# A change to a kernel

A Trainium2 kernel in raw Bass. Each change is traced through the code before it is run; then its result is given, and at the end why.

## The inputs

From the reference program:

~~~python
D_MODEL = 1024
BATCH = 1
SEQ = 1024
DEPTH = 1
DEC_BATCH = 8
DEC_SEQ = 8
PAST_LEN = 1024
PAGE_SIZE = 128
D_MIX = D_MODEL
H_DIFF = 4
QK_HEAD_DIM = D_MIX // 16
V_HEAD_DIM = 2 * QK_HEAD_DIM
DIFF_WIDTH = H_DIFF * V_HEAD_DIM
A_GROUPS = 4
A_WIDTH = D_MIX - DIFF_WIDTH
A_GROUP_DIM = A_WIDTH // A_GROUPS
CHUNK = 128
Q_COLS = H_DIFF * 2 * QK_HEAD_DIM
K_COLS = Q_COLS
V_COLS = DIFF_WIDTH
IN_COLS = Q_COLS + K_COLS + V_COLS + 2 * A_WIDTH
D_FF = 11 * D_MODEL // 4
CONV_W = 3
REL_BUCKETS = 32
REL_MAX_EXACT = REL_BUCKETS // 2
REL_MAX_DIST = 128
Q_BLOCK = 128
NORM_EPS = 1e-6
SUBLN_EPS = 1e-5
NEG_INF = -1e30
kernel_name = "hymba_diffattn_chunkmlp_convffn_step"
_drawn_inputs = setup_inputs
def setup_inputs(seed: int = 0) -> dict:
    key = jax.random.key(seed)
    ks = jax.random.split(key, 32)
    f = jnp.float32
    n_pages = PAST_LEN // PAGE_SIZE
    n_pool = (DEC_BATCH * n_pages * 5) // 4
    def nrm(k, shape, scale=1.0):
        return jax.random.normal(k, shape, f) * scale
    def gain(k, shape):
        return 1.0 + 0.05 * jax.random.normal(k, shape, f)
    page_table = jax.random.permutation(ks[5], n_pool)[:DEC_BATCH * n_pages]
    page_table = page_table.reshape(DEC_BATCH, n_pages).astype(jnp.int32)
    return {
        "x_prompt": nrm(ks[0], (BATCH, SEQ, D_MODEL)),
        "x_sample": nrm(ks[1], (DEC_BATCH, DEC_SEQ, D_MODEL)),
        "cache_k": nrm(ks[2], (DEPTH, n_pool, PAGE_SIZE, H_DIFF, 2 * QK_HEAD_DIM)),
        "cache_v": nrm(ks[3], (DEPTH, n_pool, PAGE_SIZE, H_DIFF, V_HEAD_DIM)),
        "state_conv": nrm(ks[4], (DEPTH, DEC_BATCH, CONV_W - 1, 2 * D_FF)),
        "page_table": page_table,
        "rel_bias": nrm(ks[6], (REL_BUCKETS, H_DIFF), 0.5),
        "norm_mix_pre": gain(ks[7], (DEPTH, D_MODEL)),
        "norm_mix_post": gain(ks[8], (DEPTH, D_MODEL)),
        "norm_ffn_pre": gain(ks[9], (DEPTH, D_MODEL)),
        "norm_ffn_post": gain(ks[10], (DEPTH, D_MODEL)),
        "w_in": nrm(ks[11], (DEPTH, D_MODEL, IN_COLS), D_MODEL ** -0.5),
        "lambda_q1": nrm(ks[12], (DEPTH, QK_HEAD_DIM), 0.1),
        "lambda_k1": nrm(ks[13], (DEPTH, QK_HEAD_DIM), 0.1),
        "lambda_q2": nrm(ks[14], (DEPTH, QK_HEAD_DIM), 0.1),
        "lambda_k2": nrm(ks[15], (DEPTH, QK_HEAD_DIM), 0.1),
        "subln_gain": gain(ks[16], (DEPTH, V_HEAD_DIM)),
        "sgu_ln_gain": gain(ks[17], (DEPTH, A_WIDTH)),
        "sgu_ln_bias": nrm(ks[18], (DEPTH, A_WIDTH), 0.02),
        "w_spatial": nrm(ks[19], (DEPTH, A_GROUPS, CHUNK, CHUNK), CHUNK ** -0.5),
        "b_spatial": 1.0 + nrm(ks[20], (DEPTH, A_GROUPS, CHUNK), 0.02),
        "w_out": nrm(ks[21], (DEPTH, D_MIX, D_MODEL), D_MIX ** -0.5),
        "w_up": nrm(ks[22], (DEPTH, D_MODEL, 2 * D_FF), D_MODEL ** -0.5),
        "conv_w": nrm(ks[23], (DEPTH, CONV_W, 2 * D_FF), CONV_W ** -0.5),
        "conv_b": nrm(ks[24], (DEPTH, 2 * D_FF), 0.02),
        "w_down": nrm(ks[25], (DEPTH, D_FF, D_MODEL), D_FF ** -0.5),
    }
def setup_inputs(seed=0):
    import zlib
    import numpy as np
    out = dict(_drawn_inputs(seed))
    spreads = {}
    factors = {'lambda_q2': 64.0,
     'sgu_ln_bias': 2.993,
     'b_spatial': 15.268,
     'conv_b': 3.468,
     'lambda_q1': 4.275,
     'subln_gain': 5.384}
    for name, (base, spread) in spreads.items():
        noise = np.random.default_rng([zlib.crc32(name.encode()), seed]).standard_normal(out[name].shape)
        drawn = base * np.exp(spread * noise) if base else spread * noise
        out[name] = __import__('jax').numpy.asarray(drawn.astype(out[name].dtype))
    for name, factor in factors.items():
        out[name] = (out[name] * factor).astype(out[name].dtype)
    return out
~~~

## The kernel

This version passes the check below. Parts that the changes do not touch are left out, as marked.

~~~python
import math
from contextlib import ExitStack
import numpy as np
import concourse.bass as bass
from concourse import mybir
ALU = mybir.AluOpType
ACT = mybir.ActivationFunctionType
AX = mybir.AxisListType
F32 = mybir.dt.float32
F32R = mybir.dt.float32r
I32 = mybir.dt.int32
P = 128
D = 1024
KD = D // P
SEQ = 1024
QB = SEQ // P
NB, DS = 8, 8
NS = NB * DS
NTOK = NS + SEQ
CW = 364
NPAD = 3 * CW
STEPS = SEQ // P + 1
H, DH, DV = 4, 64, 128
# ... lines 24 to 26 left out
AW = 512
# ... lines 28 to 46 left out
def bucket_lines():
    dist = 2 * P - 1 - np.arange(LINE)
    table = np.zeros((BUCKETS + 1, LINE), np.float32)
    for x, d in enumerate(dist):
# ... lines 51 to 63 left out
def build(nc, x_prompt, x_sample, cache_k, cache_v, state_conv, page_table, rel_bias,
# ... lines 65 to 72 left out
def _program(ctx, nc, x_prompt, x_sample, cache_k, cache_v, state_conv, page_table, rel_bias,
# ... lines 74 to 79 left out
    def at(name, offset, shape, dt=F32):
        return nc.alloc_sbuf_tensor_at(name, shape, dt, offset=BASE + offset)
    class Region:
        def __init__(self, start, end):
            self.at, self.end = start, end
        def put(self, name, shape, dt=F32):
            t = at(name, self.at, shape, dt)
            self.at += (int(np.prod(shape[1:])) * 4 + 31) // 32 * 32
            assert self.at <= self.end, (name, self.at, self.end)
            return t
    TOP = 212800
    ACT_BYTES = KD * NPAD * 4
    act_hi = at("act_hi", 0, [P, KD, NPAD], F32R)
    act_lo = at("act_lo", ACT_BYTES, [P, KD, NPAD], F32R)
    keep = Region(2 * ACT_BYTES, 2 * ACT_BYTES + 14000)
    ident = keep.put("ident", [P, P])
    far_min = keep.put("far_min", [P, 4, 2])
    pages = keep.put("pages", [1, NB * NPAGE], I32)
    keep.put("spare", [P, P - 8 - NB * NPAGE])
    gain = keep.put("gain", [P, D])
    sub_gain = keep.put("sub_gain", [P, DV])
    small = keep.put("small", [P, 256])
# ... lines 102 to 121 left out
    stat = keep.put("stat", [P, 128])
# ... lines 123 to 128 left out
    smp_nmax = stat[:, 60:64]
    smp_sum = stat[:, 64:68]
    smp_recip = stat[:, 68:72]
    smp_coef = stat[:, 72:76]
    s_ssq = stat[:, 80:88]
    s_mean = stat[:, 88:96]
    s_rstd = stat[:, 96:104]
    ssq2 = small[:, 180:189]
    rstd2 = small[:, 190:199]
    mean_sq2 = small[:, 200:209]
    ssq3 = small[:, 210:219]
    rstd3 = small[:, 220:229]
    mean_sq3 = small[:, 230:239]
    SCRATCH = keep.at
    scratch = keep.put("scratch", [P, 512])
# ... lines 144 to 151 stand in the diff
    proj = Region(R0, TOP)
    qT = proj.put("qT", [P, H, NTOK])
    kT = proj.put("kT", [P, H, NTOK])
    R1 = proj.at
# ... lines 156 to 161 stand in the diff
    w_hi = proj.put("w_hi", [P, 2, KD, GC], F32R)
    w_lo = proj.put("w_lo", [P, 2, KD, GC], F32R)
    norm = Region(R0, R1)
    x_in = norm.put("x_in", [P, 3, D])
    x_nrm = norm.put("x_nrm", [P, 2, D])
    junk = norm.put("junk", [P, D])
    ws_nat = norm.put("ws_nat", [P, AG, P])
    ws_bd = norm.put("ws_bd", [NS, AG, NS])
    gate = Region(proj.at, TOP)
    wsT = gate.put("wsT", [P, AG, P])
    wbT = gate.put("wbT", [NS, AG, NS])
    bs = gate.put("bs", [P, AG, P])
    bs_smp = gate.put("bs_smp", [P, AG, NB, DS])
    ln_g = gate.put("ln_g", [P, AW])
    ln_b = gate.put("ln_b", [P, AW])
    g_sum = gate.put("g_sum", [P, 2, AG, P])
    k_rows = gate.put("k_rows", [P, 2, AW])
    early = Region(R1, R2)
    rel_sb = early.put("rel_sb", [BUCKETS, H])
    rel_rep = early.put("rel_rep", [P, H, P])
    lines_sb = early.put("lines_sb", [P, LINE])
    line_out = early.put("line_out", [P, H, LINE])
    lam_in = early.put("lam_in", [P, 4, DH])
    lam_prod = early.put("lam_prod", [P, 2, DH])
    toeplitz = nc.dram_tensor("toeplitz", [H, P, LINE], F32)
    res = at("res", 0, [P, KD, NPAD])
    lo_place = Region(ACT_BYTES, 2 * ACT_BYTES)
    kt_a, kt_b, kt_mid = (lo_place.put(n, [P, 2, 4, 2, H, 32]) for n in ("kt_a", "kt_b", "kt_mid"))
    prob0 = lo_place.put("prob0", [P, 2, SEQ])
    s_prob0_late = lo_place.put("s_prob0_late", [P, 512])
    s_prob0 = at("s_prob0", 2 * ACT_BYTES + 1024, [P, 512])
    BIAS = TOP - 3 * H * 2 * P * 4
    bias = Region(BIAS, TOP)
    qp = bias.put("qp", [P, NB, H, 32])
    bias_sb = bias.put("bias_sb", [P, H, 4 * P])
    vpage0 = at("vpage0", R1, [P, NPAGE, 512])
    att = Region(R2, BIAS)
    kt_first = att.put("kt_first", [P, 2, 4, 2, H, 32])
    prob1 = att.put("prob1", [P, SEQ])
    AT_SB = att.at
    at_sb = att.put("at_sb", [P, 2, SEQ])
    o_nrm = att.put("o_nrm", [P, QB, DV])
    V1 = att.at
    vpage1 = att.put("vpage1", [P, NPAGE, 512])
    s_at = att.put("s_at", [P, NPAGE, NS])
    c_mat = att.put("c_mat", [P, 3, NS])
    own = att.put("own", [P, NB // 2, NS])
# ... lines 209 to 215 stand in the diff
    HEAD = NTOK * 4
    wo_place = [R0 + 4 * D * k for k in range(3)] + [R0 + H * HEAD + 4 * D * k for k in range(3)] + [R0 + 12 * D, R0 + H * HEAD + 12 * D]
    wo_raw = [at(f"wo_raw{k}", a, [P, D]) for k, a in enumerate(wo_place)]
    wo_lo = [at(f"wo_lo{k}", a, [P, D], F32R) for k, a in enumerate(wo_place)]
    gain_post = at("gain_post", BIAS + 4 * D, [P, D])
    gain2 = at("gain2", BIAS + 8 * D, [P, D])
    assert 12 * D <= 3 * HEAD and 16 * D <= H * HEAD
    prj = Region(R2 - STEPS * AW * 4, V1)
    wo_hi = prj.put("wo_hi", [P, KD, D], F32R)
    x_res = prj.put("x_res", [P, 2, D])
    prj = Region(R1, R2 - STEPS * AW * 4)
    y_nrm = prj.put("y_nrm", [P, 2, D])
    x_mid = prj.put("x_mid", [P, 2, D])
    s_sq = at("s_sq", S_SQ, [P, 512])
    prj = Region(V1, BIAS + 4 * D)
    x2_nrm = prj.put("x2_nrm", [P, 2, D])
    junk2 = prj.put("junk2", [P, D])
    KEEP_STATES = prj.at
# ... lines 234 to 236 left out
    conv_place = Region(prj.at, TOP)
    ffn = Region(R0, KEEP_STATES)
# ... lines 239 to 246 left out
    WU_AT = R2 - STEPS * AW * 4
# ... lines 248 to 252 left out
    h_sb = [ffn.put("h_gate", [P, NPAD]), at("h_up", SCRATCH, [P, NPAD])]
    g_hi = ffn.put("g_hi", [P, 2, NS + NTOK], F32R)
    g_lo = ffn.put("g_lo", [P, 2, SEQ], F32R)
    RAW_END = conv_place.at
    conv = conv_place.put("conv", [P, 2, NTOK])
    cp_nat = at("cp_nat", RAW_END + 4 * NTOK, [2 * JF, 2, P])
    G_HI, G_LO = 4 * (NS + NTOK), 4 * SEQ
    g2_hi = [at("g2_hi0", RAW_END - G_HI - G_LO, [P, NS + NTOK], F32R), at("g2_hi1", 0, [P, NS + NTOK], F32R)]
    g2_lo = [at("g2_lo0", RAW_END - G_LO, [P, SEQ], F32R), at("g2_lo1", G_HI, [P, SEQ], F32R)]
    wd2_hi = [at(f"wd2_hi{e}", WU_AT + 4 * D * e, [P, D], F32R) for e in range(2)]
    wd2_lo = [at(f"wd2_lo{e}", WU_AT + 4 * D * (2 + e), [P, D], F32R) for e in range(2)]
    PS = ctx.enter_context(nc.psum_tensor("PS", [P, 8, 512], F32))
    def sem(name):
        return ctx.enter_context(nc.semaphore(name))
# ... lines 267 to 271 left out
    slot_loaded = [sem(f"slot_loaded{i}") for i in range(3)]
# ... lines 273 to 285 left out
    job_ready = sem("job_ready")
# ... lines 287 to 301 left out
    gate_mul = sem("gate_mul")
    gated_kept = sem("gated_kept")
    sgu_stored = sem("sgu_stored")
# ... lines 305 to 320 left out
    turn_ready = sem("turn_ready")
# ... lines 322 to 335 left out
    GROUPS = [("va", 0), ("va", 1), ("u", 0), ("u", 1), ("k", 0), ("k", 1), ("q", 0), ("q", 1), ("v", 0), ("v", 1)]
    W_COL = {"va": AC, "u": UC, "k": KC, "q": QC, "v": VC}
    CHUNKS = [slice(CW * c, CW * (c + 1)) for c in range(3)]
    KEPT = [slice(CW * c, min(CW * (c + 1), NTOK)) for c in range(3)]
# ... lines 340 to 342 left out
    for g, (kind, half) in enumerate(GROUPS):
# ... lines 344 to 369 left out
    first_of = {}
    for n, job in enumerate(jobs):
        first_of.setdefault(job[1], n)
    last_k_took = max(took[n][1] for n, job in enumerate(jobs) if job[0] == "k")
    last_gate = max(n for n, job in enumerate(jobs) if job[0] == "gate")
    n_u_done = max(took[n][1] for n, job in enumerate(jobs) if job[0] == "u")
    NSTEP = H * QB
    OB = 4
    def width(i):
        return i % QB + 1 if i // QB < H - 1 else QB - i % QB
    def turns(i):
        return (width(i) + 3) // 4
    def turns_before(i):
        return sum(turns(j) for j in range(i))
# ... lines 384 to 395 left out
    JOINED = (QB, 2 * QB)
    PARTED = (4, QB + 4, 2 * QB + 4)
    def bank_user(i, b):
        return last_user(i - 1 if i - 1 in JOINED else i, b)
    def late_exponent(i):
        return i % 4 == 3 and i < 2 * QB + 4
    def wides_before(i):
        return sum(wide_step(j) for j in range(i))
    def score_from(i):
        return P if width(i) == 5 or i - 1 in JOINED else 512 if second_bank(i) else 0
    def score_cols(i, m):
        return PS[:, 2 * m:2 * m + 2, :].rearrange("p a b -> p (a b)")[:, score_from(i):score_from(i) + P * width(i)]
    def out_bank(i):
        return {NSTEP - 2: 1, NSTEP - 1: 2}.get(i, 6)
# ... lines 410 to 416 stand in the diff
    at_taken = sem("at_taken")
    sqk_ready = sem("sqk_ready")
    qp_ready = sem("qp_ready")
    pv_zero = sem("pv_zero")
    oscore_ready = sem("oscore_ready")
    own_biased = sem("own_biased")
    omax_ready = sem("omax_ready")
    oprob_ready = sem("oprob_ready")
    orows_ready = sem("orows_ready")
    oscaled_ready = sem("oscaled_ready")
    oturn_ready = sem("oturn_ready")
    wo_loaded = [sem(f"wo_loaded{i}") for i in range(2)]
    sscore_ready = sem("sscore_ready")
    smax_ready = sem("smax_ready")
# ... lines 431 to 440 left out
    ahead_ready = sem("ahead_ready")
# ... lines 442 to 489 left out
    cs_kept = sem("cs_kept")
    cs_stored = sem("cs_stored")
    fout_ready = sem("fout_ready")
    y_stored = sem("y_stored")
    OUT_BASE = 16 * len(GROUPS)
    UP_BASE = OUT_BASE
    def unit(u):
        return u // 4, u // 2 % 2, u % 2
    def page_index(u, p):
        pr, c, b2 = unit(u)
        return NPAGE * (2 * pr + b2) + 4 * c + p
    SMP_BANK, AT_BANK, PV_BANK, OWN_BANK = 7, 1, 3, 6
    OWN_AT = 2 * DV
    SMP_STEP = [9, 17, 28]
# ... lines 504 to 517 stand in the diff
            ring.append(("out", (i - 7) // OB))
            ring_taken.append((ot_taken, (i - 7) // OB + 1))
        if i >= 1:
            for t in range(turns_before(i - 1), turns_before(i)):
                ring.append(("turn", t))
                ring_taken.append((at_taken, t + 1))
    TILES = [7, 6, 5, 4, 3, 2, 1, 0, 8]
    WO_SPLIT = [3, 5, 4, 2, 1, 6, 7, 0]
    FIRST_K = [5, 4, 3, 2, 1, 6, 7, 0]
    PIECES = [slice(4, 6), slice(0, 4), slice(6, KD)]
    PIECE_OF = [1, 1, 1, 1, 0, 0, 2, 2]
    def ready_split(t, piece=0):
        return piece + 1 if t == 0 else t + 3
    LAST_TURNS = {("turn", turns_before(NSTEP - 2)): 1, ("turn", turns_before(NSTEP - 1)): 0}
    def ring_bank(kind, n):
        return LAST_TURNS.get((kind, n), 4 + ring.index((kind, n)) % 2)
# ... lines 534 to 544 left out
    x_next, next_gained = at("x_next", ACT_BYTES, [P, D]), at("next_gained", ACT_BYTES + 4 * D, [P, D])
# ... lines 546 to 562 left out
    def load_smp_bias(eng):
        eng.wait_ge(line_stored, 16)
        eng.wait_ge(const_ready, 5)
        for b2 in range(2):
            for h in range(H):
                for m in range(2):
                    r = 32 * h + 16 * b2 + 8 * m
                    base = h * P * LINE + P - 1
                    eng.dma_start(smp_bias[r:r + 8, 0:P], bass.AP(toeplitz, base, [[LINE - 1, 8], [1, P]])).then_inc(sbias_loaded, 16)
                    c = P + DS * (6 + b2)
                    eng.dma_start(smp_bias[r:r + 8, c:c + DS],
                                  bass.AP(toeplitz, base + P, [[LINE - 1, 8], [1, DS]])).then_inc(sbias_loaded, 16)
    def state_rows(states, q, n):
        return states[0].rearrange("b r (j c) -> j (b r) c", c=P)[8 * q:8 * q + n]
    def load_w(sp, p):
        kind, half = GROUPS[p // 2]
# ... lines 579 to 581 left out
    def act_split_w(act, g, halves=(0, 1)):
        for p in [2 * g + a for a in halves]:
            act.wait_ge(w_loaded[p % 2], 16 * (p // 2 + 1))
            if g >= 2:
                act.wait_ge(job_ready, first_of[g - 1])
# ... lines 587 to 594 left out
    def _(sp):
        for s in range(STEPS):
            if s >= 3:
                sp.wait_ge(nrm_ready, s - 2)
            sp.dma_start(x_in[0:rows(s), s % 3, :], x_tiles[s]).then_inc(slot_loaded[s % 3], 16)
# ... lines 600 to 604 left out
            if s == 2:
                sp.dma_start(pages[:], page_table.rearrange("b n -> (b n)").rearrange("(a n) -> a n", a=1)).then_inc(setup_loaded, 16)
                for i, lam in enumerate((lambda_q1, lambda_q2, lambda_k1, lambda_k2)):
                    sp.dma_start(lam_in[:, i, :], lam[0:1, :].to_broadcast([P, DH])).then_inc(setup_loaded, 16)
                sp.dma_start(sub_gain[:], subln_gain[0:1, :].to_broadcast([P, DV])).then_inc(setup_loaded, 16)
            if s == 4:
                for p in range(2, 4):
                    sp.wait_ge(w_lo_ready, p - 1)
                    load_w(sp, p)
            if s == 5:
                sp.dma_start(ws_nat[:], w_spatial[0].rearrange("g t s -> t g s")).then_inc(gate_loaded, 16)
                sp.wait_ge(const_ready, 6)
                for b in range(NB):
                    o = slice(DS * b, DS * (b + 1))
                    sp.dma_start(ws_bd[o, :, o], w_spatial[0, :, 0:DS, 0:DS].rearrange("g t s -> t g s")).then_inc(gate_loaded, 16)
                sp.dma_start(bs[:], b_spatial[0:1].to_broadcast([P, AG, P])).then_inc(gate_loaded, 16)
                sp.dma_start(ln_g[:], sgu_ln_gain[0:1, :].to_broadcast([P, AW])).then_inc(gate_loaded, 16)
                sp.dma_start(ln_b[:], sgu_ln_bias[0:1, :].to_broadcast([P, AW])).then_inc(gate_loaded, 16)
# ... lines 623 to 636 stand in the diff
            load_w(sp, p)
            if p % 2 == 1 and p // 2 - 2 < len(PAIR_SETS):
                for n in PAIR_SETS[p // 2 - 2]:
                    load_pair(n)
        load_smp_bias(sp)
        sp.dma_start(select_sb[:], select[:, :]).then_inc(sel_loaded, 16)
        sp.dma_start(gain_col, subln_gain.rearrange("a d -> d a")).then_inc(sel_loaded, 16)
        sp.wait_ge(gate_mul, STEPS)
        for i in range(2):
            sp.wait_ge(krow_stored[i], 16 * ((STEPS + 1 - i) // 2))
# ... lines 647 to 655 stand in the diff
                dst = kt[u][32 * j:32 * j + 32].rearrange("a n i p h t -> a (n i) (p h t)")
                sp.dma_start(dst, src).then_inc(kt_loaded[kt_place(u)], 16)
        def load_values(b):
            if b >= 2:
# ... lines 660 to 665 stand in the diff
        def load_w_out(ks):
# ... lines 667 to 674 stand in the diff
            if half == 1:
# ... lines 676 to 682 stand in the diff
            load_values(2 * pr)
            load_keys(4 * pr + 4)
            load_values(2 * pr + 1)
            load_keys(4 * pr + 5)
        sp.wait_ge(score_ready, 2 * QB * (H - 1))
        load_w_out(range(3))
        load_keys(2 * NB - 2)
        load_w_out(range(3, 6))
        load_keys(2 * NB - 1)
        load_values(NB - 2)
        sp.wait_ge(score_ready, 2 * NSTEP)
        load_w_out(range(6, KD))
        load_values(NB - 1)
        sp.wait_ge(nmax_ready, 2 * NSTEP)
        sp.dma_start(gain_post[:], norm_mix_post[0:1, :].to_broadcast([P, D])).then_inc(gain_loaded, 16)
# ... lines 698 to 728 left out
        def load_ffn(i, first, last):
            for t in range(2 if first else 0, 4):
                sp.wait_ge(wu_lo_ready, 4 * i + t - 1)
                c0 = (t % 2) * FF + P * (t // 2) + 2 * P * i
                src = w_up[0, :, bass.ds(c0, P)].rearrange("(k p) c -> p k c", p=P)
                sp.dma_start(wu_raw[:, t % 2], src).then_inc(w_loaded[t % 2], 16)
            for e in range(2):
                if not first:
                    sp.wait_ge(wd_lo_ready, 2 * i + e - 1)
                sp.dma_start(wd_raw[:, e, :], w_down[0, bass.ds(2 * P * i + P * e, P), :]).then_inc(wd_loaded[e], 16)
# ... lines 739 to 749 left out
        for j, q in enumerate(STATES_FIRST):
# ... lines 751 to 753 left out
        for j, q in enumerate(STATES_LAST):
# ... lines 755 to 764 left out
    def _(act):
        def take_job(n):
            kind, g, half, f, c = jobs[n]
            act.wait_ge(job_ready, n + 1)
            if kind == "va":
                nc.scalar.activation(va[0:rows(c), c, GC * half:GC * half + GC], PS[0:rows(c), bank_of[n], 0:GC],
                                     ACT.Gelu_apprx_tanh).then_inc(act_took, 1)
            elif kind == "u":
                act.wait_ge(line_stored, 16)
                act.wait_ge(lam_step, 3)
                w = KEPT[c].stop - KEPT[c].start
                nc.scalar.activation(uT[:, 2 * half + f, KEPT[c]], PS[:, bank_of[n], 0:w],
                                     ACT.Gelu_apprx_tanh).then_inc(act_took, 1)
            else:
                if c >= 2:
                    act.wait_ge(krow_stored[c % 2], 16 * (c // 2))
                nc.scalar.copy(k_rows[0:rows(c), c % 2, :], PS[0:rows(c), bank_of[n], :]).then_inc(act_took, 1)
                act.wait_ge(act_took, took[n][1])
                act.dma_start(k_out[c], k_rows[0:rows(c), c % 2, :]).then_inc(krow_stored[c % 2], 16)
# ... lines 784 to 790 stand in the diff
                src = PS[:, (2 * s + h) % 4, :].rearrange("p (k t) -> p k t", k=4)[:, :, 0:rows(s)]
                nc.scalar.copy(act_hi[:, 4 * h:4 * h + 4, cols(s)], src).then_inc(xt_hi_ready, 1)
        act.dma_start(rel_sb[:], rel_bias[:, :]).then_inc(line_loaded, 16)
        act.wait_ge(const_ready, 1)
        act.dma_start(lines_sb[0:BUCKETS + 1, :], lines[:, :]).then_inc(line_loaded, 16)
        act.wait_ge(const_ready, 4)
        nc.scalar.activation(stat[:, 104:105], neg_half, ACT.Square)
        for s in range(STEPS):
            act.wait_ge(slot_loaded[s % 3], 16 * (s // 3 + 1))
            if s >= 1:
                act.wait_ge(ssq_ready, s)
            nc.scalar.activation(junk[0:rows(s), :], x_in[0:rows(s), s % 3, :], ACT.Square,
                                 accum_out=ssq[0:rows(s), s:s + 1]).then_inc(ssq_ready, 1)
            if s >= 2:
                xt_hi(s - 1)
# ... lines 806 to 813 left out
                act_split_w(act, 1)
            if s == 4:
                act.wait_ge(line_taken, H)
                act.dma_start(bass.AP(toeplitz, 0, [[LINE, P], [P * LINE, H], [1, LINE]]), line_out[:]).then_inc(line_stored, 16)
        xt_hi(STEPS - 1)
        act.wait_ge(ws_turned, 1)
        nc.scalar.copy(wsT[:], PS[:, 2, :].rearrange("p (g t) -> p g t", g=AG)).then_inc(ws_taken, 1)
        act.wait_ge(ws_turned, 2)
        nc.scalar.copy(wbT[:], PS[0:NS, 3, 0:AG * NS].rearrange("p (g t) -> p g t", g=AG)).then_inc(ws_taken, 1)
        for n in range(STEPS - 3, STEPS):
            take_job(n)
        split = 1
        for n, (kind, g, half, f, c) in enumerate(jobs):
            if g > split - 1 and g + 1 < len(GROUPS) and g + 1 > split:
                split = g + 1
# ... lines 829 to 838 stand in the diff
        nc.scalar.activation(lam_exp, lam_sum, ACT.Exp).then_inc(lam_exp_ready, 1)
        def exponent(i, m):
            act.wait_ge(nmax_ready, 2 * i + m + 1)
            if m == 0 and i >= 2:
                act.wait_ge(turn_ready, turns_before(i - 1))
            if m == 1 and i >= 1:
                act.wait_ge(mix_ready, i)
            w = P * width(i)
            dst = prob0[:, i % 2, 0:w] if m == 0 else prob1[:, 0:w]
            nc.scalar.activation(dst, score_cols(i, m), ACT.Exp, scale=-1.0, bias=nmax[:, i % 4, m:m + 1],
                                 accum_out=prob_sum[:, i % 4, m:m + 1]).then_inc(prob_ready, 1)
        def take_turned(i):
            for t in range(turns(i)):
                at_turn = turns_before(i) + t
                act.wait_ge(turn_ready, at_turn + 1)
# ... lines 854 to 892 left out
        def split_ahead(t, piece=0):
            if t == 0 and piece == 0:
                act.wait_ge(gated_kept, AG)
                act.wait_ge(sscore_ready, 2 * (2 * NB - 2) + 2)
                act.wait_ge(turn_ready, turns_before(NSTEP - 3))
            if t == 0 and piece == 1:
                act.wait_ge(sscore_ready, 4 * NB)
# ... lines 900 to 915 left out
        def split_w_out(k):
# ... lines 917 to 921 left out
            elif k < 6:
                act.wait_ge(sscore_ready, 2)
# ... lines 924 to 927 left out
        act.wait_ge(job_ready, len(jobs))
        exponent(0, 0)
        exponent(0, 1)
        for i in range(NSTEP):
# ... lines 932 to 955 left out
            if i in SMP_STEP:
                smp_take(SMP_STEP.index(i))
# ... lines 958 to 1089 left out
        for j, q in enumerate(STATES_FIRST):
# ... lines 1091 to 1099 left out
        for t, pos in enumerate(NORM_POS[:STEPS - 1]):
# ... lines 1101 to 1111 left out
        for p, (bank, cs) in enumerate(LAST_PIECES):
# ... lines 1113 to 1115 left out
        for j, q in enumerate(STATES_LAST):
# ... lines 1117 to 1121 left out
        for p, (bank, cs) in enumerate(LAST_PIECES):
# ... lines 1123 to 1126 left out
    def _(pool):
# ... lines 1128 to 1137 left out
        def root(src, dst, i, n, scale, eps, done_sem):
            nc.gpsimd.tensor_scalar(mean_sq[0:n, i:i + 1], src, scale, eps, ALU.mult, ALU.add).then_inc(pool_step, 1)
            own_step(pool, pool_step)
            nc.gpsimd.tensor_tensor(dst, mean_sq[0:n, i:i + 1], neg_half[0:n], ALU.pow).then_inc(done_sem, 1)
# ... lines 1142 to 1148 left out
        for i, w in enumerate((wsT, wbT)):
# ... lines 1150 to 1162 left out
        pool.dma_start(sgu_v_sample[0].rearrange("b t c -> (b t) c"), va[0:NS, STEPS - 1, :]).then_inc(sgu_stored, 16)
        pool.wait_ge(sgu_stored, 16)
        pool.wait_ge(gate_mul, STEPS)
# ... lines 1166 to 1169 left out
        pool.wait_ge(job_ready, len(jobs))
# ... lines 1171 to 1180 left out
        pool.wait_ge(sscore_ready, 4 * NB)
        pool.wait_ge(turn_ready, turns_before(NSTEP))
        nc.gpsimd.memset(act_lo[:, :, NTOK:].bitcast(F32), 0.0).then_inc(pad_zero, 1)
        def root2(src, mean, dst, t, src_sem, n, done_sem):
# ... lines 1185 to 1188 left out
            nc.gpsimd.tensor_tensor(dst[0:r, c], mean[0:r, c], neg_half[0:r], ALU.pow).then_inc(done_sem, 1)
# ... lines 1190 to 1201 left out
        def ffn_pool(i, first, last):
# ... lines 1203 to 1206 left out
            nc.gpsimd.tensor_copy(cwi[:], cw[:, :, :, bass.ds(2 * i, 2)]).then_inc(cwi_ready, 1)
            for half in range(2):
                nc.gpsimd.tensor_copy(hsw[:, half, :, :, 0:2], stT[:, bass.ds(JF * half + 2 * i, 2)]).then_inc(hsp_ready, 1)
# ... lines 1210 to 1212 left out
        def keep_states(i):
            for half in range(2):
                nc.gpsimd.tensor_copy(stT[:, bass.ds(JF * half + 2 * i, 2)], hsw[:, half, :, :, DS:]).then_inc(cs_kept, 1)
                nc.gpsimd.tensor_copy(cpT[:, bass.ds(JF * half + 2 * i, 2)], cpw[:, half]).then_inc(cs_kept, 1)
# ... lines 1217 to 1225 left out
        for t, pos in enumerate(NORM_POS[:STEPS - 1]):
# ... lines 1227 to 1243 left out
    def _(dve):
        def bias_tables():
# ... lines 1246 to 1248 left out
            for h in range(H):
# ... lines 1250 to 1287 left out
                dve_split_w(dve, 0, (1,))
            if s == 1:
                take_line(2)
            if s == 2:
                take_line(3)
                lam_tables()
            if s == 8:
                dve_split_w(dve, 1)
        xt_lo(STEPS - 1)
        split = 1
        def layer_stats(s):
            r = rows(s)
            dve.wait_ge(act_took, STEPS + s + 1)
            nc.vector.bn_stats(ln_stats[0:r, 8 * s:8 * s + 6], va[0:r, s, :]).then_inc(dve_step, 1)
            own_step(dve, dve_step)
# ... lines 1303 to 1313 stand in the diff
            dve.wait_ge(ln_rstd_ready, s + 1)
            nc.vector.tensor_scalar(va[0:r, s, :], va[0:r, s, :], ln_mv[0:r, s, 0:1], ln_rstd[0:r, s:s + 1],
                                    ALU.subtract, ALU.mult).then_inc(vc_ready, 1)
        def far_max(i, m):
            dve.wait_ge(first_ready, 2 * wides_before(i) + m + 1)
            nc.vector.tensor_reduce(far_min[:, i % 4, m:m + 1], score_cols(i, m)[:, 0:edge(i)], AX.X, ALU.min).then_inc(far_ready, 1)
        def near_max(i, m):
            h, w = i // QB, P * width(i)
            dve.wait_ge(score_ready, 2 * (i + 1 if i in JOINED else i) + m + 1)
            if wide_step(i):
                dve.wait_ge(far_ready, 2 * wides_before(i) + m + 1)
            c = edge(i) if wide_step(i) else 0
            near = score_cols(i, m)[:, c:w]
            nc.vector.tensor_tensor_reduce(near, near, bias_sb[:, h, 4 * P - (w - c):4 * P], 1.0,
                                           far_min[:, i % 4, m:m + 1] if wide_step(i) else -NEG, ALU.add, ALU.min,
# ... lines 1329 to 1347 left out
        def place_queries():
            dve.wait_ge(qp_zero, 1)
            dve.wait_ge(sqk_ready, 2)
            for b2 in range(2):
                for m in range(2):
                    d = slice(DH * m, DH * m + DH)
                    dst = qp[d].rearrange("p (r b) h c -> p r b h c", b=2)[:, :, b2, :, 16 * b2 + DS * m:16 * b2 + DS * m + DS]
                    src = sq[d].rearrange("p h (r b q) -> p r b h q", b=2, q=DS)[:, :, b2]
                    nc.vector.tensor_copy(dst, src).then_inc(qp_ready, 1)
# ... lines 1357 to 1366 left out
        def smp_softmax(pr, c):
            dve.wait_ge(sscore_ready, 8 * pr + 4 * c + 4)
# ... lines 1369 to 1421 left out
        def split_w_out(k):
            dve.wait_ge(wo_hi_ready, WO_SPLIT.index(k) + 1)
# ... lines 1424 to 1427 left out
            dve.wait_ge(lam_step, 4)
            nc.vector.tensor_tensor(neg_lam, lam_dif, lam_exp[:, 0:1], ALU.subtract).then_inc(lam_ready, 1)
            place_queries()
            dve.wait_ge(sel_loaded, 32)
            dve.wait_ge(lam_ready, 1)
            nc.vector.scalar_tensor_tensor(row_coef, select_sb[:, 65:66], neg_lam, select_sb[:, 64:65],
                                           ALU.mult, ALU.add).then_inc(rowcoef_step, 1)
            nc.vector.tensor_scalar(gain_col, gain_col, 1.0 - LAM_INIT, None, ALU.mult).then_inc(rowcoef_step, 1)
            dve.wait_ge(bias_loaded, 16)
            dve.wait_ge(bias_zero, 1)
            for i in range(2):
                for m in range(2):
                    near_max(i, m)
        for n, (kind, g, half, f, c) in enumerate(jobs):
# ... lines 1442 to 1457 stand in the diff
            if kind in ("q", "k"):
                w = KEPT[c].stop - KEPT[c].start
                dst = (qT if kind == "q" else kT)[:, 2 * half + f, KEPT[c]]
                if kind == "q":
                    nc.vector.tensor_scalar(dst, PS[:, bank_of[n], 0:w], -DH ** -0.5, None, ALU.mult).then_inc(dve_took, 1)
                else:
                    nc.vector.tensor_copy(dst, PS[:, bank_of[n], 0:w]).then_inc(dve_took, 1)
            elif kind == "gate":
                s, w = c, rows(c)
                b_of = bs[:] if s < STEPS - 1 else bs_smp[:].rearrange("p g b t -> p g (b t)")
                if s == 0:
                    dve.wait_ge(act_took, n_u_done)
                    dve.wait_ge(gate_loaded, 16 * (4 + NB))
                    dve.wait_ge(bs_ready, NB)
                if s >= 2:
                    dve.wait_ge(gate_mul, s - 1)
                ps = PS[:, bank_of[n], :].rearrange("p (g t) -> p g t", g=AG)[:, :, 0:w]
                nc.vector.tensor_tensor(g_sum[:, s % 2, :, 0:w], ps, b_of, ALU.add).then_inc(dve_took, 1)
                dve.wait_ge(dve_took, took[n][1])
                nc.vector.tensor_tensor(uT[:, :, cols(s)], g_sum[:, s % 2, :, 0:w], uT[:, :, cols(s)],
                                        ALU.mult).then_inc(gate_mul, 1)
            else:
                r = rows(c)
                vh = slice(GC * half, GC * half + GC)
                if c == 0 and half == 0:
                    dve.wait_ge(job_ready, last_gate + 1)
                    dve.wait_ge(sgu_stored, 16)
                nc.vector.tensor_copy(v_all[0:r, c, vh], PS[0:r, bank_of[n], 0:GC]).then_inc(dve_took, 1)
# ... lines 1486 to 1492 stand in the diff
                if wide_step(i):
                    far_max(i, 0)
                    far_max(i, 1)
                else:
                    near_max(i, 0)
            if i == 3:
                out_norm(i - 3)
            if i >= 1:
                mix(i - 1)
            if i == 1:
                own_max()
            if i in ZERO_STEP and i >= 28:
                zero_values()
            if i == NSTEP - 3:
# ... lines 1507 to 1526 left out
            if i - 1 in SMP_STEP:
                take_rows(SMP_STEP.index(i - 1))
# ... lines 1529 to 1548 left out
        def x2_lo(t):
            for h in range(2):
                dve.wait_ge(xt_hi_ready, 2 * STEPS + 2 * t + h + 1)
                src = PS[:, turn_bank(t, h), :].rearrange("p (k t) -> p k t", k=4)[:, :, 0:rows(t)]
                dst = cols(TILES[t])
                nc.vector.tensor_tensor(act_lo[:, 4 * h:4 * h + 4, dst], src, act_hi[:, 4 * h:4 * h + 4, dst].bitcast(F32),
# ... lines 1555 to 1559 left out
        for t in range(STEPS):
# ... lines 1561 to 1593 left out
            if t == 2:
                for g in range(2):
                    dve.wait_ge(oturn_ready, g + 1)
                    src = PS[:, 1 + g, :].rearrange("p (b h c) -> p h b c", b=4, h=H)[:, :, :, 0:DS]
                    dst = res[:, 0:H, 4 * DS * g:4 * DS * g + 4 * DS].rearrange("p h (b q) -> p h b q", b=4)
                    nc.vector.tensor_scalar(dst, src, gain_col, None, ALU.mult).then_inc(sout_ready, 1)
# ... lines 1600 to 1612 left out
        def add_down(base, n):
            t, half = n // 2, n % 2
            dve.wait_ge(down_ready, base + n + 1)
            dst = y_acc[:, t, 512 * half:512 * half + 512]
            nc.vector.tensor_tensor(dst, dst, PS[:, 6 + half, :], ALU.add).then_inc(ybank_free, 1)
# ... lines 1618 to 1719 left out
        def last_add(t, half):
            s, n = LAST_TILES[t], 2 * t + half
            dve.wait_ge(down_ready, SHARES + n + 1)
            dst = y_acc[:, s, 512 * half:512 * half + 512]
            nc.vector.tensor_tensor(dst, dst, PS[:, LAST_BANK[t % 4] + half, :], ALU.add).then_inc(ybank_free, 1)
        def last_piece(p):
            bank, cs = LAST_PIECES[p]
            dve.wait_ge(down_ready, SHARES + 2 * (STEPS - 1) + p + 1)
            dst = y_acc[:, STEPS - 2, cs]
            nc.vector.tensor_tensor(dst, dst, PS[:, bank, 0:cs.stop - cs.start], ALU.add).then_inc(ybank_free, 1)
# ... lines 1730 to 1744 left out
        def fold_sample():
            dve.wait_ge(half_moved, 16)
            dve.wait_ge(ybank_free, SHARES + 2 + 2)
            dst = y_acc[0:NS, STEPS - 1, :]
            nc.vector.tensor_tensor(dst, dst, y_fold, ALU.add).then_inc(half_added, 1)
# ... lines 1750 to 1790 left out
    def _(pe):
# ... lines 1792 to 1797 left out
        def project(n):
            kind, g, half, f, c = jobs[n]
            if n == first_of[g]:
# ... lines 1801 to 1806 left out
            if kind == "krow":
                if c == 0:
                    pe.wait_ge(dve_took, last_k_took)
                for h in range(H):
# ... lines 1811 to 1819 left out
            else:
# ... lines 1821 to 1828 left out
                for i, (lhs, rhs) in enumerate(pairs):
# ... lines 1830 to 1833 left out
            mm.then_inc(job_ready, 1)
# ... lines 1835 to 1860 left out
        for i, (w, n) in enumerate(((ws_nat, P), (ws_bd, NS))):
# ... lines 1862 to 1866 left out
        def scores(i, only=None):
# ... lines 1868 to 1874 left out
            for j, (c, e) in enumerate(parts):
# ... lines 1876 to 1893 left out
        def ring_free(kind, n):
            at_fill = ring.index((kind, n))
# ... lines 1896 to 1924 left out
                bank = 0
            first = min(width(OB * g), width(OB * g + OB - 1))
            for i in range(OB * g, OB * g + OB):
                c0 = P * (width(i) - first)
                mm = nc.tensor.transpose(PS[:, bank, c0:c0 + P], o_nrm[:, i % QB, :], ident[:])
            mm.then_inc(ot_ready, 1)
        def own_scores():
            pe.wait_ge(qp_ready, 4)
            for pr in range(NB // 2):
                for b2 in range(2):
                    for h in range(H):
                        mm = nc.tensor.matmul(PS[32 * h:32 * h + 32, OWN_BANK, NS * pr:NS * pr + NS], qp[:, 2 * pr + b2, h, :], sk[:, h, :],
                                              start=(b2 == 0), stop=(b2 == 1))
            mm.then_inc(oscore_ready, 1)
        def smp_scores(j):
# ... lines 1940 to 1946 stand in the diff
                out = PS[32 * h:32 * h + 32, SMP_BANK, ks].rearrange("r (p i t) -> r i p t", p=2, t=32)
                mm = nc.tensor.matmul(out, qp[:, 2 * pr + b2, h, :], kt[u][:, j % 2, :, :, h, :],
                                      start=(j % 4 == 0), stop=(j % 4 == 3))
            mm.then_inc(sscore_ready, 1)
        def smp_turn(pr):
            pe.wait_ge(cmat_ready, 3 * pr + 3)
            for p in range(NPAGE):
                mm = nc.tensor.matmul(PS[:, AT_BANK, NS * p:NS * p + NS], s_prob[pr][p // 4][:, P * (p % 4):P * (p % 4) + P], c_mat[:, p // 4, :],
                                      start=True, stop=True)
            mm.then_inc(sat_ready, 1)
            pe.wait_ge(pv_zero, pr + 1)
            nc.tensor.matmul(PS[0:NS, PV_BANK, OWN_AT:OWN_AT + NS], own[:, pr, :], c_mat[:, 2, :], start=True, stop=True).then_inc(sat_ready, 1)
        def smp_weigh(b):
            pr, b2 = b // 2, b % 2
# ... lines 1961 to 1963 left out
            for p in range(NPAGE):
                for h in range(H):
# ... lines 1966 to 1968 left out
            for h in range(H):
# ... lines 1970 to 1973 left out
        for i in range(NSTEP):
# ... lines 1975 to 1982 left out
            if i in SMP_STEP:
                smp_turn(SMP_STEP.index(i))
            if i - 1 in SMP_STEP:
                smp_weigh(2 * SMP_STEP.index(i - 1) + 1)
# ... lines 1987 to 2002 left out
            if i in SMP_STEP:
                smp_weigh(2 * SMP_STEP.index(i))
# ... lines 2005 to 2026 left out
        def out_products(t, k, first, last):
            parts = ((act_hi, wo_hi[:, k]), (act_hi, wo_lo[k]), (act_lo, wo_hi[:, k]))[:3 if t < STEPS - 1 else 2]
            for half in range(2):
                for j, (a, w) in enumerate(parts):
# ... lines 2031 to 2033 left out
        for t in range(STEPS):
# ... lines 2035 to 2038 left out
            for j, k in enumerate(FIRST_K if t == 0 else range(KD)):
# ... lines 2040 to 2042 left out
                if t == 0:
                    pe.wait_ge(wo_lo_ready, WO_SPLIT.index(k) + 1)
# ... lines 2045 to 2081 left out
        def up_chunk(half, c):
            parts = [(a, b, k) for k in range(KD) for a, b in ((wu_hi, act_hi), (wu_hi, act_lo), (wu_lo, act_hi))]
            for j, (a, b, k) in enumerate(parts):
# ... lines 2085 to 2099 left out
        def ffn_pe(i, first, last):
            for t in range(4):
# ... lines 2102 to 2111 left out
                if last and t == 3:
                    pe.wait_ge(cs_kept, 4 * (NIT - 1))
                    pe.wait_ge(ybank_free, SHARES + 2)
                    for j, q in enumerate(STATES_FIRST):
# ... lines 2116 to 2131 left out
        def down_share(i):
# ... lines 2133 to 2135 left out
            for n in range(YJ):
# ... lines 2137 to 2139 left out
                for j, (g, w, e) in enumerate(parts):
# ... lines 2141 to 2149 left out
        def share_before(t, half):
            for j, (g, w, e) in enumerate(down_parts(LAST_TILES[t])):
                nc.tensor.matmul(PS[:, LAST_BANK[t % 4] + half, :], g, w[:, e, 512 * half:512 * half + 512], start=(j == 0), stop=False)
        def share_last(t, half):
            for e in range(2):
# ... lines 2155 to 2163 left out
                for j, (g, w) in enumerate(parts):
# ... lines 2165 to 2191 left out
        for bank, cs in LAST_PIECES:
            pe.wait_ge(ybank_free, SHARES + 2 + PIECE_FREE[bank])
            whole = [(g, w[:, e], e) for g, w, e in down_parts(STEPS - 2)] + [(g, w, e) for e in range(2) for g, w in last_parts(STEPS - 2, e)]
            for j, (g, w, e) in enumerate(whole):
# ... lines 2196 to 2199 left out
        for j, q in enumerate(STATES_LAST):
# ... lines 2201 to 2204 left out
_INS = ["x_prompt", "x_sample", "cache_k", "cache_v", "state_conv", "page_table", "rel_bias",
# ... lines 2206 to 2208 left out
_OUTS = [(1, SEQ, D), (NB, DS, D), (1, 1, SEQ, H, 2 * DH), (1, 1, SEQ, H, DV), (1, 1, 2, 2 * FF),
         (1, NB, DS, H, 2 * DH), (1, NB, DS, H, DV), (1, NB, 2, 2 * FF), (1, NB, DS, AW)]
def kernel(**inputs):
# ... lines 2212 to 2223 left out
    for i, shape in enumerate(_OUTS):
# ... lines 2225 to 2228 left out
~~~

## The check

Each version is built for the chip and then run in the instruction-level simulator with its race detector on. The run must end, and the outputs must be finite and agree with the reference within bounds. A version can fail by a data race, a semaphore race, a deadlock, NaN or inf, wrong values, a read of memory that it has not written, or a refusal by the build. The simulator fills memory that was never written with NaN and refuses most reads of bytes that still belong to an earlier tile.

## Change 1, to the kernel above

~~~diff
--- before.py
+++ after.py
@@ -144,8 +144,7 @@
     v_smp = keep.put("v_smp", [P, AW])
     smp_bias = keep.put("smp_bias", [P, P + 14 * DS])
     select_sb = keep.put("select_sb", [P, 66])
-    k_tok = [at("k_tok0", 2 * ACT_BYTES + 1024, [P, 2, 512]), at("k_tok1", SCRATCH, [P, 2, 512]),
-             at("k_tok2", keep.at, [P, 2, 512])]
+    k_turned = [at("k_turned0", 2 * ACT_BYTES + 1024, [P, 2 * 512]), at("k_turned1", SCRATCH, [P, 2 * 512])]
     keys_t = nc.dram_tensor("keys_t", [4 * NB, 4, 32, 4, 2 * H * 32], F32)
     sq, sk = (at(n, 2 * ACT_BYTES + 1024 + 1024 * i, [P, H, NS]) for i, n in enumerate(("sq", "sk")))
     R0 = keep.at
@@ -156,6 +155,7 @@
     uT = proj.put("uT", [P, AG, NTOK])
     va = proj.put("va", [P, STEPS, AW])
     R2 = proj.at
+    k_tok = [at(f"k_tok{i}", a + 4096 * (i % 3), [P, 2, 512]) for i, a in enumerate(3 * [R0] + 3 * [R2 - STEPS * AW * 4])]
     v_all = at("v_all", R2 - STEPS * AW * 4, [P, STEPS, AW])
     GC = 256
     w_raw = proj.put("w_raw", [P, 2, 4, GC])
@@ -209,7 +209,7 @@
     s_own = att.put("s_own", [NS, NS])
     S_SQ = att.at
     s_prob1 = att.put("s_prob1", [P, 512])
-    kt = [kt_first] + [kt_a, kt_mid, kt_b] * 5
+    kt = [kt_first, at("kt_second", V1, [P, 2, 4, 2, H, 32])] + [kt_mid, kt_b, kt_a] * 5
     vpage = [vpage0, vpage1]
     s_prob = [[s_prob0, s_prob1], [s_prob0, s_prob1], [s_prob0_late, s_prob1], [s_prob0, s_prob1]]
     o_rows = [scratch, at("o_rows1", 2 * ACT_BYTES + 3072, [P, 512])]
@@ -410,7 +410,7 @@
     sbias_loaded = sem("sbias_loaded")
     sel_loaded = sem("sel_loaded")
     ktok_turned = sem("ktok_turned")
-    ktok_stored = sem("ktok_stored")
+    ktok_stored = [sem(f"ktok_stored{i}") for i in range(2)]
     kt_loaded = [sem(f"kt_loaded{i}") for i in range(3)]
     vp_loaded = [sem(f"vp_loaded{i}") for i in range(2)]
     qp_zero = sem("qp_zero")
@@ -504,14 +504,18 @@
     ZERO_STEP = [8, 16, 28, 32]
     NPAIR = NB * NPAGE // 2
     PAIR_SETS = [range(0, 5), range(5, 10), range(10, 15), range(15, 20), range(20, 25), range(25, 29), range(29, 32)]
-    TOK_OF = [2 * (n % 2) if n < 25 else 0 for n in range(NPAIR)]
+    NQ_PAIR = 25
+    TOK_OF = [n % 3 if n < NQ_PAIR else 3 + n % 3 for n in range(NPAIR)]
     def jobs_of(g):
         return [n for n, job in enumerate(jobs) if job[1] == g]
     PAIR_AT = [jobs_of(k + 1)[j * len(jobs_of(k + 1)) // len(pairs)] for k, pairs in enumerate(PAIR_SETS) for j in range(len(pairs))]
-    def tok_uses(n):
-        return TOK_OF[:n].count(TOK_OF[n])
+    NORM_AT = [first_of[2] + 1 + s for s in range(STEPS + 1)]
+    def slot_count(n):
+        return 48 + 32 * (sum(b % 3 == TOK_OF[n] % 3 for b in TOK_OF[:n]) + 1)
     def kt_place(u):
-        return max(u - 1, 0) % 3
+        return (u - 2) % 3 if u >= 2 else u
+    def kt_count(u):
+        return 64 * (sum(kt_place(v) == kt_place(u) for v in range(u)) + 1)
     ring, ring_taken = [], []
     for i in range(NSTEP + 1):
         if i < NSTEP and i % OB == 3 and i >= 7:
@@ -623,14 +627,17 @@
         n_pool = cache_k.shape[1]
         def load_pair(n):
             b = TOK_OF[n]
-            if tok_uses(n):
-                sp.wait_ge(ktok_turned, max(m for m in range(n) if TOK_OF[m] == b) + 1)
-            else:
+            if n == 0:
                 sp.wait_ge(nrm_ready, STEPS)
+            if n == NQ_PAIR:
+                sp.wait_ge(gate_mul, STEPS)
+                sp.wait_ge(sgu_stored, 16)
+            if n >= 3:
+                sp.wait_ge(ktok_turned, n - 2)
             for a in range(2):
                 at_page = page_index(n // 2, 2 * (n % 2) + a)
                 page = sp.value_load(pages[0:1, at_page:at_page + 1], min_val=0, max_val=n_pool - 1)
-                sp.dma_start(k_tok[b][:, a, :], cache_k[0, bass.ds(page, 1)].rearrange("a t h d -> t (a h d)")).then_inc(slot_loaded[b], 16)
+                sp.dma_start(k_tok[b][:, a, :], cache_k[0, bass.ds(page, 1)].rearrange("a t h d -> t (a h d)")).then_inc(slot_loaded[b % 3], 16)
         sp.wait_ge(setup_loaded, 16 * 6)
         for p in range(4, 2 * len(GROUPS)):
             sp.wait_ge(w_lo_ready, p - 1)
@@ -647,9 +654,9 @@
         skewed = bass.AP(toeplitz, P - 1, [[LINE - 1, P], [P * LINE, H], [1, 2 * P]])
         sp.dma_start(bias_sb[:, :, 2 * P:], skewed).then_inc(bias_loaded, 16)
         def load_keys(u):
-            if u == 1:
-                sp.wait_ge(kt_loaded[0], 64)
-            if u >= 4:
+            if u in (2, 3):
+                sp.wait_ge(kt_loaded[u - 2], 64)
+            if u >= 5:
                 sp.wait_ge(sscore_ready, 2 * (u - 3) + 2)
             for j in range(4):
                 src = bass.AP(keys_t, (2 * u * 4 * 32 * 4 + j) * 256, [[4 * 256, 32], [32 * 4 * 256, 8], [1, 256]])
@@ -660,6 +667,8 @@
                 sp.wait_ge(pv_ready, b - 1)
             elif b == 0:
                 sp.wait_ge(gated_kept, AG)
+            else:
+                sp.wait_ge(sscore_ready, 4)
             for p in range(NPAGE):
                 page = sp.value_load(pages[0:1, NPAGE * b + p:NPAGE * b + p + 1], min_val=0, max_val=n_pool - 1)
                 sp.dma_start(vpage[b % 2][:, p, :], cache_v[0, bass.ds(page, 1)].rearrange("a t h d -> t (a h d)")).then_inc(vp_loaded[b % 2], 16)
@@ -667,8 +676,11 @@
             for k in ks:
                 sp.dma_start(wo_raw[k][:], w_out[0, P * k:P * k + P, :]).then_inc(wo_loaded[k // 6], 16)
         sp.wait_ge(w_lo_ready, 2 * len(GROUPS))
-        sp.wait_ge(ktok_stored, 16 * NPAIR)
+        for i in range(2):
+            sp.wait_ge(ktok_stored[i], 16 * NPAIR // 2)
         load_keys(0)
+        sp.wait_ge(job_ready, first_of[len(GROUPS) - 1])
+        load_keys(1)
         v_jobs = [n for n, job in enumerate(jobs) if job[0] == "v"]
         for i, n in enumerate(v_jobs):
             kind, g, half, f, s = jobs[n]
@@ -676,7 +688,6 @@
                 sp.wait_ge(*took[n])
                 sp.dma_start(v_out[s], v_all[0:rows(s), s, :]).then_inc(rows_stored, 16)
         sp.wait_ge(job_ready, len(jobs))
-        load_keys(1)
         for pr in range(NB // 2 - 1):
             load_keys(4 * pr + 2)
             load_keys(4 * pr + 3)
@@ -784,7 +795,7 @@
         def store_pair(n):
             act.wait_ge(ktok_turned, n + 1)
             dst = keys_t[n].rearrange("i d j c -> (i d) (j c)")
-            act.dma_start(dst, k_tok[1][:].rearrange("p a c -> p (a c)")).then_inc(ktok_stored, 16)
+            act.dma_start(dst, k_turned[n % 2][:]).then_inc(ktok_stored[n % 2], 16)
         def xt_hi(s):
             for h in range(2):
                 act.wait_ge(xt_ready, 2 * s + h + 1)
@@ -829,10 +840,11 @@
                 act_split_w(act, split)
             if kind in ON_ACT and n >= STEPS:
                 take_job(n)
-            if n in PAIR_AT:
-                store_pair(PAIR_AT.index(n))
+            if n - 1 in PAIR_AT:
+                store_pair(PAIR_AT.index(n - 1))
         last_q_took = max(took[n][1] for n, job in enumerate(jobs) if job[0] == "q")
         act.wait_ge(dve_took, last_q_took)
+        act.wait_ge(ktok_stored[0], 16 * NPAIR // 2)
         nc.scalar.activation(sq[:], qT[:, :, 0:NS], ACT.Copy, scale=-1.0).then_inc(sqk_ready, 1)
         nc.scalar.copy(sk[:], kT[:, :, 0:NS]).then_inc(sqk_ready, 1)
         act.wait_ge(lam_step, 3)
@@ -1303,11 +1315,11 @@
             nc.vector.bn_aggr(ln_mv[0:r, s, :], ln_stats[0:r, 8 * s:8 * s + 6]).then_inc(mv_ready, 1)
         def turn_pair(n):
             b = TOK_OF[n]
-            dve.wait_ge(slot_loaded[b], 48 + 32 * (tok_uses(n) + 1))
-            if n >= 1:
-                dve.wait_ge(ktok_stored, 16 * n)
+            dve.wait_ge(slot_loaded[b % 3], slot_count(n))
+            if n >= 2:
+                dve.wait_ge(ktok_stored[n % 2], 16 * (n // 2))
             blocks = k_tok[b][:].rearrange("p a (h j c) -> p j (a h) c", h=H, c=32)
-            turned = k_tok[1][:].rearrange("p a c -> p (a c)").rearrange("p (j n t) -> p j n t", j=4, t=32)
+            turned = k_turned[n % 2][:].rearrange("p (j n t) -> p j n t", j=4, t=32)
             nc.vector.transpose(turned, blocks).then_inc(ktok_turned, 1)
         def center(s):
             r = rows(s)
@@ -1442,16 +1454,16 @@
             if g > split - 1 and g + 1 < len(GROUPS) and g + 1 > split:
                 split = g + 1
                 dve_split_w(dve, split)
-                if g == 2:
-                    for s in range(STEPS):
-                        layer_stats(s)
-                        if s >= 1:
-                            center(s - 1)
-                    center(STEPS - 1)
             if n == len(jobs) - 1:
                 ahead()
             if n in PAIR_AT:
                 turn_pair(PAIR_AT.index(n))
+            if n in NORM_AT:
+                s = NORM_AT.index(n)
+                if s < STEPS:
+                    layer_stats(s)
+                if s >= 1:
+                    center(s - 1)
             if kind in ON_ACT:
                 continue
             dve.wait_ge(job_ready, n + 1)
@@ -1486,7 +1498,7 @@
                 if c == STEPS - 1:
                     dve.wait_ge(dve_took, took[n][1])
                     if half == 0:
-                        dve.wait_ge(ktok_stored, 16 * NPAIR)
+                        dve.wait_ge(ktok_stored[1], 16 * NPAIR // 2)
                     nc.vector.tensor_copy(v_smp[0:NS, vh], v_all[0:NS, c, vh]).then_inc(v_kept, 1)
         for i in range(NSTEP):
             if i >= 2 and early(i):
@@ -1940,7 +1952,7 @@
             u = j // 2
             pr, c, b2 = unit(u)
             ks = slice(2 * P * (j % 2), 2 * P * (j % 2) + 2 * P)
-            pe.wait_ge(kt_loaded[kt_place(u)], 64 * ((u - 1) // 3 + 1 + (kt_place(u) == 0)))
+            pe.wait_ge(kt_loaded[kt_place(u)], kt_count(u))
             if b2 == 0 and u >= 2:
                 pe.wait_ge(sprob_ready, u // 2)
             for h in range(H):
~~~

### Trace

1. The diff, in order.
 - `k_tok` becomes six load buffers: three at `R0`, three at the start of `va`. New `k_turned` pair, in `gain` and at `SCRATCH`.
 - `kt` gains `kt_second` at `V1`, so u=1 leaves `kt_a`.
 - `ktok_stored` becomes two semaphores.
 - `NQ_PAIR`, `TOK_OF`, `NORM_AT`, `slot_count`, `kt_place` and `kt_count` are new or rewritten.
 - `load_pair` has new waits and uses `slot_loaded[b % 3]`.
 - `load_keys` and `load_values` have new waits; `load_keys(1)` moves earlier.
 - `store_pair` reads `k_turned` one job later; ACT waits before `sq`.
 - `turn_pair` has new counts. Layer norm is spread over ten jobs. The `v_smp` wait and PE's `kt_loaded` wait change.

2. Buffer addresses. `k_turned0` is 4096 bytes at 2*ACT_BYTES+1024. `ident` 512, `far_min` 32, `pages` 256 and `spare` 224 add to 1024, so it lies exactly over `gain`. `k_turned1` covers `scratch` (2048) and `v_smp` (2048), ending where `smp_bias` begins. `k_tok0..2` cover R0 to R0+12288, exactly the three `x_in` slots. `k_tok3..5` cover the first 12288 bytes of `va`, slots 0 to 5. No region grows.

3. Could a first load strike live `x_in` or `gain`? Pair 0 waits `nrm_ready >= STEPS`, and pairs 1 and 2 follow on SP. Normalisation of all nine tiles consumes `x_in` and `gain`. Turn 0 writes `gain` only after pair 0's load, so it inherits that order.

4. Load counts. Each `slot_loaded` receives three x loads, 48. Pair 0 waits 80 on slot 0, pair 3 waits 112, pair 25 (slot 1, eight earlier uses) waits 48+32*9=336. Pair n+3's two DMAs are issued after `ktok_turned >= n+1`, and turn n already waited for its full count. The Trainium skill's DMA page warns that two DMAs in flight on one semaphore can fill each other's count; here a wait covers both DMAs of a pair together, so the partial count is never used.

5. Buffer switch at 25. Pair 22 was in buffer 1; pair 25 goes to buffer 4 and waits `ktok_turned >= 23`, closing the semaphore reuse. Pairs 25 to 31 use 4,5,3,4,5,3,4. Pair 28 waits 26 turns, so pair 25 has been read. Pairs 20 to 24 are turned in group 5 on DVE, before DVE writes `qT` at R0 in group 6. Pair 31 is turned in group 7, before DVE's `v_all` writes. `kT` begins at R0+17408, clear of the buffers.

6. Could the `va` buffers be loaded over live data? Pair 25 waits `gate_mul >= STEPS`, after every gate product, and `sgu_stored >= 16`. Later pairs follow on SP. This closes the write hazard.

7. Does that wait hang? DVE turns pair 25 at the first job of group 6, so all gate jobs must precede it. The lines constructing gate jobs are left out. Printed code shows that gates depend on all `u` jobs (groups 2 and 3) and precede `v`; it does not show them in group 6 or 7. This remains an unproved possibility.

8. Turned buffers. Turn 2 waits `ktok_stored[0] >= 16`, turn 3 `ktok_stored[1] >= 16`, turn 31 `ktok_stored[1] >= 240`. Each is the full count of the stores before it on that parity. Store n+2 is issued only after turn n+2, so the counts do not mix. ACT now stores at job `PAIR_AT[n] + 1`. Turn n+2 comes at least two jobs after turn n, so DVE has already passed the job whose result ACT needs. With five pairs over six jobs the last index is 4 and the store falls at 5.

9. Can SP and the splitting engines lock? In set 0, pairs 3 and 4 need turns 0 and 1; their loads precede them. Group 2 weights p=4,5 are issued before set 0, and DVE needs only those before turn 0. In set 1, pair 9 needs turn 6, fed by earlier loads in the same set. In set 6, pair 31 needs turn 28, in group 6. The cycle does not form, apart from the question in step 7.

10. Layer norm. `NORM_AT` runs from `first_of[2]+1` to +10. `layer_stats(0)` waits `act_took` 10 and `layer_stats(8)` 18, all `va` jobs. `center(0)` follows `layer_stats(1)`, and the tenth entry performs `center(8)`. Twelve `u` jobs occupy groups 2 and 3 (two halves, two f, three chunks), so the last centring precedes their end. `dve.wait_ge(act_took, n_u_done)` puts gate use after them. No statistic is lost, and the Pool interchange keeps its order.

11. Final overwrites. NPAIR is 32, so `16 * NPAIR // 2` is 256, sixteen stores per parity. ACT waits 256 on parity 0 before `sq` and `sk`, which are inside `k_turned0`. DVE waits 256 on parity 1 before `v_smp`. SP waits for both before reading `keys_t`.

12. Is `kt_second` over live weights? V1 is R2+8192+4096+8192+4096 = R2+24576. `w_raw` takes 8192 and `w_hi` 16384, so `w_lo` starts exactly there; one of its slots is 8192 bytes, the size of `kt_second`. That slot is index 0. SP waits `w_lo_ready` 20, then `job_ready >= first_of[9]`, which completes every job of group 8. Group 9 would use slot 1 by alternation. The slot subscript is left out; `act_split_w` waiting on `first_of[g - 1]` agrees with two alternating slots.

13. Could `vpage1`, also at V1, overwrite unread keys? `load_values(1)` waits `sscore_ready >= 4`; u=1 is j=2,3, so PE has finished it. Those scores need only loads 0 and 1, so this wait has no cycle. Later b>=2 loads retain `pv_ready`.

14. Key rotation. u=2 is `kt_mid`, 3 `kt_b`, 4 `kt_a`, then repeats to u=15 `kt_b`, the same buffers as before for u>=2. u=4 needs no score wait because `kt_a` is first written there, after all projection jobs. u=5 waits 6, the end of u=2. Counts are 64,64,128,128,64,192 for u=0..5. Loads 2 and 3 wait 64 on their semaphores; later loads wait for the earlier use's scores. No count is ambiguous. The list has 17 entries for u up to 15.

15. Operands. `k_turned` is [P,1024], and its four-way split matches the transpose input as before. DVE reads and writes SBUF, and the store has a legal DRAM side.

16. Forecast: the riskiest access is `kt_second` landing on the low weight split, closed by `job_ready >= first_of[9]`. The remaining doubt is unseen gate placement behind pair 25. No printed line establishes a fault, so a pass is the likelier result.

Verdict before the run: it passes the check (chance of passing: 77 in 100).

### Result

The version passed the check. It also gave the right result on a Trainium2 chip.

## Why change 1 passed

A near version failed with a data race:

~~~text
RaceCondition: Single-core race (core 0)
WRITE(act_lo_50) without proper synchronization with prior op WRITE(kt_mid_103) that updates kt_loaded1 to 336, but this WRITE only waited on kt_loaded1 >= 320. The prior op is SDMA packets on HWDGE queue of SP (qSPDynamicHW) engines 0,1,2,3,4,5,6,7,8,9,10,11,12,13,14,15 (#270 on engine 0).
Prior Instruction I-2004 :  SP DMACopy wait:S[sscore_ready]>=26 out=[dt.float32@kt_mid_103_set:[[2048, 32], [256, 8], [1, 256]]] in=[dt.float32@keys_t_set+3932160:[[1024, 32], [32768, 8], [1, 256]]] queue=qSPDynamicHW mode=Copy oob_is_err=True cce_op=AluOpType.bypass single_packet=False ant_dge_precooked=True  update:S[kt_loaded1]+=16
[cut]
~~~

From that version to this one:

~~~diff
--- before.py
+++ after.py
@@ -210,5 +210,5 @@
     S_SQ = att.at
     s_prob1 = att.put("s_prob1", [P, 512])
-    kt = [kt_first, at("kt_second", V1, [P, 2, 4, 2, H, 32])] + [kt_a, kt_mid, kt_b] * 5
+    kt = [kt_first, at("kt_second", V1, [P, 2, 4, 2, H, 32])] + [kt_mid, kt_b, kt_a] * 5
     vpage = [vpage0, vpage1]
     s_prob = [[s_prob0, s_prob1], [s_prob0, s_prob1], [s_prob0_late, s_prob1], [s_prob0, s_prob1]]
~~~

The fragile place is which buffer takes the last keys, u=15, because `act_lo` is refilled over them at the tail. By the code, `lo_place` puts `kt_a` at bytes 0 to 8192 of `act_lo`, `kt_b` at 8192 to 16384 and `kt_mid` at 16384 to 24576. One `act_lo` row takes 4368 bytes, so `PIECES[0] = slice(4, 6)` is bytes 17472 to 26208, over `kt_mid`. Piece 0 waits `sscore_ready` for `2 * (2 * NB - 2) + 2` = 30, the end of u=14; piece 1, `slice(0, 4)`, waits for 32.

The line `[kt_mid, kt_b, kt_a] * 5` gives u=14 `kt_mid` and u=15 `kt_b`, as in the kernel before, so each piece's wait covers the keys beneath it.

The near version's `[kt_a, kt_mid, kt_b] * 5` puts u=15 in `kt_mid`. The message agrees: `sscore_ready>=26` is 2*(15-3)+2, offset 3932160 is 15*262144, and 336 is the first 16 of the sixth use after 5*64=320. The conflicting `act_lo` write is likely piece 0; its instruction is cut. The rule, from the code and the message: a write over loaded bytes must be ordered after the last reader of them, which here has itself waited for the full load count. The passing version also ran right on the chip; the near one's chip behaviour is not run.

The trace in hindsight. The deciding step is 14: u=2, 3, 4 map to `kt_mid`, `kt_b`, `kt_a`, "the same buffers as before for u>=2", which recounts correctly. It never laid those buffers against `act_lo` or the 30 and 32 score waits, and step 16 named `kt_second` as riskiest instead, so the real risk was closed only indirectly. Steps 7 and 10 rest on left-out job-list lines, step 12 on a left-out slot subscript; step 3 leans on unseen normalisation lines. The result settles that the wait on `gate_mul` behind pair 25 forms no cycle, and that `kt_second` met no race with the weight split in the checked run.

To carry over. When a buffer rotation is shifted or given an extra first place, work out which buffer the last uses land in and compare it, in bytes, with whatever later overwrites that memory and the exact count that writer waits for.
